# A change to a kernel

A Trainium2 kernel in Tile. Each change is traced through the code before it is run; then its result is given, and at the end why.

## The inputs

From the reference program:

~~~python
D_MODEL = 1024
BATCH = 1
SEQ = 512
DEPTH = 1
DN_HEADS = 4
DN_HEAD_DIM = 128
DN_WIDTH = DN_HEADS * DN_HEAD_DIM
CONV_WIDTH = 4
CHUNK = 64
SWA_HEADS = 8
SWA_KV_HEADS = 2
SWA_GROUP = SWA_HEADS // SWA_KV_HEADS
SWA_HEAD_DIM = 64
SWA_WIDTH = SWA_HEADS * SWA_HEAD_DIM
SWA_KV_WIDTH = SWA_KV_HEADS * SWA_HEAD_DIM
WINDOW = 128
MIX_WIDTH = DN_WIDTH + SWA_WIDTH
IN_SIZES = (3 * DN_WIDTH, DN_WIDTH, DN_HEADS, DN_HEADS, SWA_WIDTH, SWA_KV_WIDTH, SWA_KV_WIDTH)
IN_COLS = sum(IN_SIZES)
N_EXPERTS = 32
TOP_K = 4
D_FF = D_MODEL
SWIGLU_ALPHA = 1.702
SWIGLU_LIMIT = 7.0
MOE_BLOCK = 128
EPS = 1e-6
NEG = -1e30
kernel_name = 'hybrid_deltanet_swa_moe_adaln'
_drawn_inputs = setup_inputs
def setup_inputs(seed: int = 0) -> dict:
    key = jax.random.key(seed)
    ks = jax.random.split(key, 24)
    L = DEPTH
    def nrm(k, shape, scale):
        return jax.random.normal(k, shape, jnp.float32) * scale
    dt = jnp.exp(jax.random.uniform(ks[8], (L, DN_HEADS), jnp.float32,
                                    math.log(1e-3), math.log(1e-1)))
    return {
        'x': nrm(ks[0], (BATCH, SEQ, D_MODEL), 1.0),
        'c': nrm(ks[1], (BATCH, D_MODEL), 1.0),
        'w_ada': nrm(ks[2], (L, D_MODEL, 6 * D_MODEL), 0.5 * D_MODEL ** -0.5),
        'b_ada': nrm(ks[3], (L, 6 * D_MODEL), 0.02),
        'norm1_w': 1.0 + nrm(ks[4], (L, D_MODEL), 0.02),
        'w_in': nrm(ks[5], (L, D_MODEL, IN_COLS), D_MODEL ** -0.5),
        'conv_w': nrm(ks[6], (L, CONV_WIDTH, 3 * DN_WIDTH), CONV_WIDTH ** -0.5),
        'a_log': jnp.log(jax.random.uniform(ks[7], (L, DN_HEADS), jnp.float32, 1.0, 16.0)),
        'dt_bias': dt + jnp.log(-jnp.expm1(-dt)),
        'dn_norm_w': 1.0 + nrm(ks[9], (L, DN_HEAD_DIM), 0.02),
        'q_norm_w': 1.0 + nrm(ks[10], (L, SWA_HEAD_DIM), 0.02),
        'k_norm_w': 1.0 + nrm(ks[11], (L, SWA_HEAD_DIM), 0.02),
        'sinks': nrm(ks[12], (L, SWA_HEADS), 1.0),
        'w_out': nrm(ks[13], (L, MIX_WIDTH, D_MODEL), MIX_WIDTH ** -0.5),
        'norm2_w': 1.0 + nrm(ks[14], (L, D_MODEL), 0.02),
        'w_router': nrm(ks[15], (L, D_MODEL, N_EXPERTS), D_MODEL ** -0.5),
        'b_router': nrm(ks[16], (L, N_EXPERTS), 0.01),
        'w_up': nrm(ks[17], (L, N_EXPERTS, D_MODEL, 2 * D_FF), D_MODEL ** -0.5),
        'b_up': nrm(ks[18], (L, N_EXPERTS, 2 * D_FF), 0.01),
        'w_down': nrm(ks[19], (L, N_EXPERTS, D_FF, D_MODEL), D_FF ** -0.5),
        'b_down': nrm(ks[20], (L, N_EXPERTS, D_MODEL), 0.01),
    }
def setup_inputs(seed=0):
    import zlib
    import numpy as np
    out = dict(_drawn_inputs(seed))
    spreads = {}
    factors = {'norm1_w': 5.3,
     'dn_norm_w': 6.733,
     'q_norm_w': 8.0,
     'k_norm_w': 8.0,
     'sinks': 44.136,
     'norm2_w': 11.554,
     'b_router': 21.733,
     'b_up': 48.695,
     'b_down': 177.061}
    for name, (base, spread) in spreads.items():
        noise = np.random.default_rng([zlib.crc32(name.encode()), seed]).standard_normal(out[name].shape)
        drawn = base * np.exp(spread * noise) if base else spread * noise
        out[name] = jnp.asarray(drawn.astype(out[name].dtype))
    for name, factor in factors.items():
        out[name] = (out[name] * factor).astype(out[name].dtype)
    return out
~~~

## The kernel

This version passes the check below. Parts that the changes do not touch are left out, as marked.

~~~python
from collections import defaultdict
from contextlib import ExitStack
import numpy as np
import concourse.bass as bass
import concourse.tile as tile
from concourse import mybir
from concourse._compat import with_exitstack
F32 = mybir.dt.float32
F32R = mybir.dt.float32r
I32 = mybir.dt.int32
U32 = mybir.dt.uint32
AF = mybir.ActivationFunctionType
OP = mybir.AluOpType
AX = mybir.AxisListType
PSUM = bass.MemoryType.PSUM
DRAM = bass.MemoryType.DRAM
P = 128
D = 1024
T = 512
NT = T // P
KT = D // P
NE = 32
TOPK = 4
EPS = 1e-6
BIG = 1e33
RING = 3
RING2 = 9
RING3 = 3
RINGE = 1
OVQ = 17
THEN, THEN1 = 2, 6
RINGS = {"w": RING2, "r": RING, "v": RING3 - 1, "vy": 1, "e": RINGE}
SLACK = 0.1
CONV_END = "V"
PR = {"swa": 1, "conv": 5, "cend": 4, "in": 4, "late": 1, "z": 2, "load": 1, "yS": 7, "fin": 3, "rt": 4, "yT": 3, "rec": 1, "oout": 2}
UBANKS = 6
SLOT = 2048
ROWS = 640
CAP = 640
OVER = 128
SW = 256
NSTAT = 1
NB = [4] + [7, 5, 5, 4, 4, 4] + [3] * 9 + [2] * 14 + [1] * 2
NBMAX = max(NB)
SEQ = [4, 2, 3, 2, 4, 2, 2, 2, 3, 3, 3, 2, 4, 5, 2, 4, 3, 2, 2, 3, 2, 7, 2, 3, 3, 2, 5, 2, 2, 1, 3, 1]
ORDER = []
for _n in SEQ:
    ORDER.append(next(_r for _r in range(NE) if NB[_r] == _n and _r not in ORDER))
def _bonus(e):
    return np.where(e < NSTAT, 100000 * (NSTAT - e), 0)
LASTING = ("ID", "I64", "IOTA", "JADD64", "CAPR", "PIDX")
def _constants():
# ... lines 53 to 70 left out
    parts += [
# ... lines 72 to 81 left out
        ("KCOL", (NE - 1 - p % NE + _bonus(p % NE))[:, None]),
        ("CAPR", np.broadcast_to((32 * np.asarray(NB))[None, :], (P, NE))),
        ("RELM", np.where((rel >= 0) & (rel < 128), rel, BIG)),
    ]
# ... lines 86 to 93 left out
CST, COFF = _constants()
NLAST = sum(COFF[_n][1] for _n in LASTING)
def _ap(t, offset, dims):
    return bass.AP(tensor=t.tensor, offset=t.offset + offset, ap=[list(d) for d in dims])
class Flow:
    LAT = {"P": 0.12, "V": 0.2, "S": 0.2, "G": 0.2, "D": 2.5, "N": 0.0}
    def __init__(self, depth):
        self.depth, self.taken, self.back = depth, defaultdict(int), defaultdict(list)
        self.free, self.done, self.tasks, self.now = defaultdict(float), {}, [], 0.0
    def mark(self, *key):
        self.done[key] = self.now
    def give(self, *tags):
        for t in tags:
            self.back[t].append(self.now)
    def add(self, prio, gen):
        t = [prio, len(self.tasks), self.now, None, gen]
        self.tasks.append(t)
        self.step(t)
    def step(self, t):
        t[3] = next(t[4], None)
        while t[3] is not None and not isinstance(t[3][0], str):
            if not all(k in self.done for k in t[3]):
                return
            t[2] = max([t[2]] + [self.done[k] for k in t[3]])
            t[3] = next(t[4], None)
    def start(self, t):
        at = max(t[2], self.free[t[3][0][0]])
        for tag in t[3][2:]:
            n = self.taken[tag] - self.depth[tag]
            if n >= len(self.back[tag]):
                return None
            if n >= 0:
                at = max(at, sorted(self.back[tag])[n])
        return at
# ... lines 128 to 155 left out
def layer_kernel(ctx: ExitStack, tc: tile.TileContext, A, out, probe=None):
    nc = tc.nc
    V, S, G, TE = nc.vector, nc.scalar, nc.gpsimd, nc.tensor
    def see(name, ap):
        if probe is not None:
            probe(name, ap)
    def bc(ap, shape):
        return ap.to_broadcast(shape)
    const = ctx.enter_context(tc.tile_pool(name="const", bufs=1))
    ring = ctx.enter_context(tc.tile_pool(name="ring", reuse_waits="tile", bufs=RING))
    dram = ctx.enter_context(tc.tile_pool(name="dram", bufs=1, space=DRAM))
    def slot(name):
        return ring.tile([P, SLOT], F32, name=name, tag="r")
    mix = ExitStack()
    early = ExitStack()
    ce = early.enter_context(tc.tile_pool(name="ce", bufs=1, reuse_waits="tile"))
    me = early.enter_context(tc.tile_pool(name="me", reuse_waits="tile", bufs=2))
    first = ExitStack()
    ma = first.enter_context(tc.tile_pool(name="ma", reuse_waits="tile", bufs=3))
    mo = mix.enter_context(tc.tile_pool(name="mo", reuse_waits="tile", bufs=2, side="right"))
    mf = mix.enter_context(tc.tile_pool(name="mf", reuse_waits="tile", bufs=2, side="right"))
    mh = mix.enter_context(tc.tile_pool(name="mh", reuse_waits="tile", bufs=2, side="right"))
    mz = mix.enter_context(tc.tile_pool(name="mz", reuse_waits="tile", bufs=2, side="right"))
    ppD = mix.enter_context(tc.tile_pool(name="ppD", bufs=3, space=PSUM))
    ppO = mix.enter_context(tc.tile_pool(name="ppO", bufs=1, space=PSUM))
    ppS = mix.enter_context(tc.tile_pool(name="ppS", bufs=2, space=PSUM))
    ppA = mix.enter_context(tc.tile_pool(name="ppA", bufs=2, space=PSUM))
    def bank(tag, name):
        return {"a": ppA, "d": ppD, "s": ppS, "o": ppO}[tag].tile([P, 512], F32, name=name, tag=tag)
    def pool_of(tag):
        return {"z": mz, "h": mh, "oS": mo, "kv": mo}.get(tag, mf if tag in ("x", "cv", "sv", "hh") else me)
    def big(tag, name, bufs):
        return pool_of(tag).tile([P, 2048], F32, name=name, tag=tag, bufs=bufs)
    def wk(tag, name, bufs, n=T):
        return pool_of(tag).tile([P, n], F32, name=name, tag=tag, bufs=bufs)
# ... lines 191 to 193 left out
    cst = const.tile([P, NLAST], F32, name="cst")
    cse = ce.tile([P, CST.shape[1] - NLAST], F32, name="cse")
    def C(name, a=0, b=None):
        o, w = COFF[name]
        t, o = (cst, o) if o < NLAST else (cse, o - NLAST)
        return t[:, o + a:o + (w if b is None else b)]
# ... lines 200 to 216 left out
    small = ce.tile([P, 48], F32, name="small")
    for n, a, w in (("a_log", 0, 4), ("dt_bias", 4, 4), ("sinks", 8, 8), ("b_router", 16, 32)):
        G.dma_start(small[:, a:a + w], _ap(A[n], 0, [[0, P], [1, w]]))
    bada = me.tile([24, 256], F32, name="bada", bufs=1)
    G.dma_start(bada, b_ada.rearrange("o (r n) -> (o r) n", n=256))
    eps_t = ce.tile([P, 4], F32, name="eps_t")
# ... lines 223 to 225 left out
    TAGS = {"cv": 4, "hu": 3, "act": 3, "aT": 4}
    one = const.tile([P, 1], F32, name="one")
    V.memset(one, 1.0)
    def rsqrt(out_, in_, bias, scale):
        S.activation(out_, in_, AF.Ln, bias=bias, scale=scale)
        S.activation(out_, out_, AF.Exp, scale=-0.5)
    def rsqrt_exact(out_, in_, eps, scale, tmp):
        V.tensor_scalar(in_, in_, scale, eps, op0=OP.mult, op1=OP.add)
        S.activation(out_, in_, AF.Ln)
        S.activation(out_, out_, AF.Exp, scale=-0.5)
        V.tensor_tensor(tmp, out_, out_, op=OP.mult)
        V.scalar_tensor_tensor(tmp, tmp, -0.5, in_, op0=OP.mult, op1=OP.mult)
        V.scalar_tensor_tensor(out_, tmp, 1.5, out_, op0=OP.add, op1=OP.mult)
    cols = ce.tile([P, 83], F32, name="cols")
    def columns(t, a, n):
        ps = bank("d", "ps_rows")
        TE.transpose(ps[:, 0:n], t, ident[:n, :n])
        V.tensor_copy(cols[:, a:a + n], ps[:, 0:n])
    columns(rows0, 0, 8)
    state = {}
    def behind(late, early):
        tc.add_manual_dep(late.ins, early.ins.name,
                          mybir.DependencyInfo(mybir.DependencyClass.NoSync, mybir.DependencyReason.DATA), reason="order")
    def high(x_, hi):
        S.copy(hi.bitcast(F32R), x_)
    def low(x_, hi, lo, eng):
        eng.tensor_tensor(lo.bitcast(F32R), x_, hi, op=OP.subtract)
        return hi.bitcast(F32R), lo.bitcast(F32R)
    def split(x_, hi, lo, eng):
        high(x_, hi)
        return low(x_, hi, lo, eng)
    def mm3(acc, w, x_, start, stop):
        for q, (a, b) in enumerate(((0, 0), (0, 1), (1, 0))):
            TE.matmul(acc, lhsT=w[a], rhs=x_[b], start=start and q == 0, stop=stop and q == 2)
    cact = ce.tile([P, 8], F32, name="cact")
    def silu_c():
        S.activation(cact, cols[:, 0:8], AF.Exp, scale=-1.0)
        V.tensor_scalar(cact, cact, 1.0, None, op0=OP.add)
        V.reciprocal(cact, cact)
        V.tensor_tensor(cact, cact, cols[:, 0:8], op=OP.mult)
    rstd = ce.tile([P, 3, NT], F32, name="rstd")
    ss1 = ce.tile([P, 2, NT], F32, name="ss1")
# ... lines 268 to 286 left out
    sc1 = ce.tile([P, 2, 8], F32, name="sc1")
    a1 = ce.tile([P, 8], F32, name="a1")
# ... lines 289 to 292 left out
    def weigh(acc, w, k):
        if k:
            V.scalar_tensor_tensor(acc, w, cact[:, k:k + 1], acc, op0=OP.mult, op1=OP.add)
        else:
            V.tensor_scalar(acc, w, cact[:, 0:1], None, op0=OP.mult)
    zt = [big("z", "sw", 2) for _ in range(2)]
    swt = [t[:, :1536].rearrange("p (i n) -> p i n", n=768) for t in zt]
    av = ce.tile([P, NT, 8], F32, name="av")
# ... lines 301 to 304 left out
    def fetch(k):
        w = {0: lambda n: big("l1", n, 1), 4: slot}.get(k, lambda n: ma.tile([P, SLOT], F32, name=n, tag="a"))("wa")
        acc[k] = w = w.rearrange("p (k r n) -> p k r n", r=2, n=P)
        for r in range(2):
            nc.sync.dma_start(w[:, :, r], adv[:, :, D * r + P * k:D * r + P * k + P])
        if k % 2 == 0:
            raw[k // 2] = slot("wt")[:, :1552].rearrange("p (k n) -> p k n", n=776)
            nc.sync.dma_start(raw[k // 2], wiv[:, k:k + 2, 2048:2824])
            wl[k // 2] = (big("l", "wl", 3) if k < 6 else big("l1", "wl", 1))[:, :1552].rearrange("p (k n) -> p k n", n=776)
    def weigh_block(k, a, b):
        for q in range(a, b):
            weigh(acc[k][:, 0], acc[k][:, q], q)
    def sum_rows(k):
        for r in range(2):
            TE.matmul(pm[:, 2 * k + r:2 * k + r + 1], lhsT=acc[k][:, 0, r], rhs=one, start=True, stop=True)
    def modulate(k):
        V.tensor_tensor(sc1[:, :, k], pm[:, 2 * k:2 * k + 2], cols[:, 16:32].rearrange("p (r k) -> p r k", r=2)[:, :, k], op=OP.add)
        V.scalar_tensor_tensor(a1[:, k:k + 1], sc1[:, 1, k:k + 1], 1.0, cols[:, 8 + k:9 + k], op0=OP.add, op1=OP.mult)
        hm[k] = wk("cv", "hm", 4)
        S.activation(hm[k], hT[k], AF.Identity, bias=sc1[:, 0, k:k + 1], scale=a1[:, k:k + 1])
    def tok_mm(i, k):
        for acc_, n0, n1, j, n in ((tq[i], 8, 520, 0, 1), (tkv[i // 2][:, 256 * (i % 2):256 * (i % 2) + 256], 520, 776, i % 2, 2)):
            mm3(acc_, [h[:, P * i:P * i + P] for h in hx[k]], [w[:, n0:n1] for w in wtok[k]],
                k == 0 and j == 0, k == KT - 1 and j == n - 1)
    def win_half(t, lo, hf, eng):
        hs = slice(D * hf, D * hf + D)
        h, l = split(t[:, hs], wk("x", "wih", 4, D), lo[:, hs], eng)
        return [(h[:, 256 * k:256 * k + 256], l[:, 256 * k:256 * k + 256]) for k in range(4)]
# ... lines 333 to 340 left out
    with tc.manual_schedule(engines={nc.vector.engine, nc.scalar.engine, nc.tensor.engine}):
        for k in range(KT + 1):
# ... lines 343 to 352 left out
            if k < KT:
# ... lines 354 to 357 left out
                if k == 3:
                    w0 = ma.tile([P, SLOT], F32, name="wi", tag="a")
# ... lines 360 to 370 left out
    def tv(n):
        return 0.09 + 0.001 * n
    def ts(n):
        return 0.17 + 0.00073 * n
    def tg_(n):
        return 0.2 + 0.002 * n
    gb = ce.tile([P, NT, 2, 4], F32, name="gb")
    ea = ce.tile([P, 4], F32, name="ea")
    xa = ce.tile([P, NT, 4], F32, name="xa")
    mn = ce.tile([P, NT, 4], F32, name="mn")
    be = ce.tile([P, NT, 4], F32, name="be")
    gP = ce.tile([P, 2, 2, 8], F32, name="gP")
    egc = ce.tile([P, 2, 8], F32, name="egc")
    ekd = ce.tile([P, 2, 8], F32, name="ekd")
    dec = ce.tile([P, 2, 2, 8], F32, name="dec")
# ... lines 386 to 403 left out
        S.activation(mn, mn, AF.Ln, bias=one1)
# ... lines 405 to 407 left out
        V.scalar_tensor_tensor(xa, xa, 0.0, mn, op0=OP.max, op1=OP.add)
        V.scalar_tensor_tensor(gb[:, :, 0, :], xa, -1.0, bc(ea[:, None, :], [P, NT, 4]), op0=OP.mult, op1=OP.mult)
        V.tensor_scalar(be, be, 1.0, None, op0=OP.add)
# ... lines 411 to 439 left out
    def sigmoid(a, e):
        yield "S", ts(T)
        S.activation(e, a, AF.Abs)
        yield "S", ts(T)
        S.activation(e, e, AF.Exp, scale=-1.0)
        yield "S", ts(T)
        S.activation(e, e, AF.Ln, bias=one1)
        yield "V", tv(T)
        V.scalar_tensor_tensor(e, a, 0.0, e, op0=OP.min, op1=OP.subtract)
        yield "S", ts(T)
        S.activation(e, e, AF.Exp)
# ... lines 451 to 469 left out
    def project(c0, j):
        a = None
        for k in range(KT):
            yield [("win", c0, k // 4)]
            yield ("P", 0.66) + (("a",) if k == 0 else ())
            if a is None:
                a = bank("a", "ps_ch")
            mm3(a, [w[:, P * j:P * j + P] for w in wins[c0, k // 4][k]], hx[k], k == 0, k == KT - 1)
        return a
    def conv_end(a, ct, dst, key):
        def tap(i):
            return cols[:, 32 + 12 * i + ct:33 + 12 * i + ct]
        yield "S", ts(T), "cv"
        y = wk("cv", "cv", 4)
        S.activation(y, a, AF.Copy, scale=tap(3))
# ... lines 485 to 508 left out
    def gate_end(a, h):
        yield "N", 0.0, "cv"
        e = wk("cv", "sg", 4)
        yield from sigmoid(a, e)
        yield "V", tv(T)
        V.scalar_tensor_tensor(state["zT"][:, h, :], a, cols[:, 80:81], e, op0=OP.mult, op1=OP.mult)
        flow.give("a", "cv")
        flow.mark("z", h)
    def gate(p, prio):
        yield [("values", 2, 1)]
        if p == 0:
            state["zT"] = big("z", "zT", 2).rearrange("p (h t) -> p h t", t=T)
        for j in range(2):
            a = yield from project(1536 + 256 * p, j)
            flow.add(prio, gate_end(a, 2 * p + j))
        flow.give("x", "x", "r")
        flow.mark("zmm", p)
    modd = dram.tile([4, D], F32, name="modd")
    g2s = const.tile([P, 256], F32, name="g2s")
    lw = {}
    def late_loads():
        spare = [t[:, D * q:D * q + D] for t in (oSt, state["LL"]) for q in range(2)]
        for r in range(2, 6):
            for k in range(KT):
                yield "D&", 1.5, "lp"
                n = (KT * r + k) % 6
                lw[r, k] = spare[n] if n < 4 else lp.tile([P, D], F32, name="wl", tag="a", bufs=2)
                nc.sync.dma_start(lw[r, k], adv[:, k, D * r:D * r + D])
                flow.mark("lw", r, k)
# ... lines 538 to 565 left out
    kS = const.tile([P, T], F32, name="kS")
    ssq = ce.tile([P, NT, 10], F32, name="ssq")
    rq = ce.tile([P, NT, 10], F32, name="rq")
    rt = ce.tile([P, NT, 10], F32, name="rt")
    qS, po = {}, {}
    def newton(out_, in_, eps, scale, tmp):
        yield "V", 0.15
        V.tensor_scalar(in_, in_, scale, eps, op0=OP.mult, op1=OP.add)
        yield "S", 0.45
        S.activation(out_, in_, AF.Ln)
        S.activation(out_, out_, AF.Exp, scale=-0.5)
        yield "V", 0.45
        V.tensor_tensor(tmp, out_, out_, op=OP.mult)
        V.scalar_tensor_tensor(tmp, tmp, -0.5, in_, op0=OP.mult, op1=OP.mult)
        V.scalar_tensor_tensor(out_, tmp, 1.5, out_, op0=OP.add, op1=OP.mult)
# ... lines 581 to 593 left out
    def swa_heads(i):
# ... lines 595 to 614 left out
        qS[i] = lp.tile([P, 4, P], F32, name="qS", bufs=2)
# ... lines 616 to 621 left out
    def swa_weights(i, kv):
# ... lines 623 to 626 left out
        L = state["LL"][:, 1024 * kv:1024 * kv + 1024].rearrange("p (h k) -> p h k", k=256)
# ... lines 628 to 643 left out
        mx, nm, den, es = (me.tile([P, 4], F32, name=f"sm{q}") for q in range(4))
# ... lines 645 to 656 left out
        V.tensor_tensor(den, den, es, op=OP.add)
# ... lines 658 to 664 left out
    def swa_values(i, kv):
        yield [("weights", i, kv)] + ([("values", i, 0)] if kv else [])
        L = state["LL"][:, 1024 * kv:1024 * kv + 1024].rearrange("p (h k) -> p h k", k=256)
        kts = range(0 if i else 1, 2)
        for kt in kts:
# ... lines 670 to 691 left out
    def flat(t):
        return t.rearrange("p n c -> p (n c)")
    def col3(t, n, m):
        return bc(t[:, :, None], [P, n, m])
    def mat(name):
        return ml.tile([P, 8, 64], F32, name=name, tag="m", bufs=7)
    def pairs(dst, lhs, rhs):
        for n in range(8):
            for hp in range(2):
                o = slice(64 * hp, 64 * hp + 64)
                TE.matmul(dst[o, 64 * n:64 * n + 64], lhsT=lhs[o, n, :], rhs=rhs(o, n), start=True, stop=True)
    U64, ST64, I64 = (bc(C(n)[:, None, :], [P, 8, 64]) for n in ("U64", "ST64", "I64"))
    LV = [bc(C(f"LV{i}")[:, None, :], [P, 8, 64]) for i in range(6)]
    Vt, Kg, Kd, aq, Am, XTs = {}, {}, {}, {}, {}, {}
    nrm = ce.tile([P, 6, 2, 8], F32, name="nrm")
    M = 8 * 64
# ... lines 708 to 738 left out
        V.tensor_scalar(rqp, rqp, EPS, float(P), op0=OP.add, op1=OP.mult)
        flow.give("d")
        flow.mark("rq", p)
    def decay(p):
# ... lines 743 to 750 left out
        TE.matmul(pD, lhsT=C("USTR"), rhs=flat(Gm), start=True, stop=True)
        flow.give("m")
        yield "S", ts(M), "m"
        E = mat("E")
# ... lines 755 to 763 left out
        aq[p] = ml.tile([P, 8, 64], F32, name=f"aq{p}", bufs=1)
# ... lines 765 to 826 left out
    def levels(p):
        for i in range(1, 6):
            if i > 2:
                yield [("Y", p, i - 2)]
            yield [("A", p)]
            yield "G", tg_(M), "m"
            BT = state["BT", p, i] = mat("BT")
            G.tensor_tensor(BT, Am[p], LV[i], op=OP.mult)
            flow.mark("BT", p, i)
        flow.give("m")
    def flipped(X, name):
        yield "P", 1.0, "d"
        pt = bank("d", "ps_XT")
        pairs(pt, X, lambda o, n: ident[o, o])
        yield "S", ts(M), "m"
        XT = mat(name)
        S.copy(flat(XT), pt)
        flow.give("d")
        return XT
    def again(p, i, X):
        state["XT"] = yield from flipped(X, "XT")
        flow.mark("XT", p, i)
    def inverse(p):
        yield [("A", p)]
        yield "V", tv(M), "m"
        XT = mat("XT")
        V.tensor_tensor(XT, Am[p], LV[0], op=OP.mult)
        yield "V", tv(M)
        V.tensor_tensor(XT, XT, I64, op=OP.add)
# ... lines 856 to 859 left out
        X = mat("X")
        S.copy(flat(X), pX)
        flow.give("d")
        for i in range(1, 6):
# ... lines 864 to 866 left out
            BT = state["BT", p, i]
# ... lines 868 to 871 left out
            Y = mat("Y")
# ... lines 873 to 885 left out
            if i < 5:
# ... lines 887 to 890 left out
                X = X2
            flow.give("m", "m")
            XT = XT2
# ... lines 894 to 927 left out
    g2p = const.tile([P, 512], F32, name="g2p")
    h2d = dram.tile([ROWS, D], F32, name="h2d")
    ted = dram.tile([2 * NE * CAP, 1], F32, name="ted")
    sums = const.tile([P, 2, NT, NE], F32, name="sums")
    gsa, ohs = sums[:, 0], sums[:, 1]
    oha = kS.rearrange("p (i k e) -> p i k e", k=TOPK, e=NE)
    slots = const.tile([P, NT, 3, TOPK], F32, name="slots")
    ten = const.tile([P, SW], F32, name="ten")
    def modulation(*names):
        gm = big("hh", "gm", 2)
        for q, n in enumerate(names):
            r = ("g1", "s2", "a2", "g2").index(n)
            yield [("late", r + 2)]
            bcv[n] = gm[:, D * q:D * q + D]
            yield "D&", 1.5
            nc.sync.dma_start(bcv[n], bc(modd[r:r + 1], [P, D]))
            flow.mark(n)
# ... lines 945 to 1016 left out
    def out_delta(i):
        yield [("wod",), ("yS", i), ("oT", 2 * i + 1)]
        for hf in range(2):
            a = None
            for j in range(4):
                yield ("P", 0.86) + (("a",) if j == 0 else ())
                if a is None:
                    a = bank("a", "ps_y")
                TE.matmul(a, lhsT=state["oT"][:, j, P * i:P * i + P], rhs=wo[4 + j][:, 512 * hf:512 * hf + 512],
                          start=(j == 0), stop=(j == 3))
            flow.add(PR["rt"] - 1, out_end(i, hf, a))
    def out_end(i, hf, a):
        yield "V", tv(T), "cv"
        tmp = wk("cv", "yt", 4)
        V.tensor_tensor(tmp, a, bcv["g1"][:, 512 * hf:512 * hf + 512], op=OP.mult)
        flow.give("a")
        yield "V", tv(T)
        yv = y1[i][hf]
        V.tensor_tensor(yv, yv, tmp, op=OP.add)
        flow.give("cv")
        flow.mark("y", i, hf)
# ... lines 1038 to 1053 left out
    def router_bias():
        yield [("wr",), ("s2",)]
        s2c = ce.tile([P, KT], F32, name="s2c")
        state["sb"] = sb = ce.tile([P, NE], F32, name="sb")
# ... lines 1058 to 1093 left out
    def rooms():
        yield [("oT", 7)]
        if "room" not in state:
            state["room"] = True
            t = big("z", "room", 2)
            spare.extend([[t[:, 512 * q:512 * q + 512] for q in (0, 1)], [t[:, 512 * q:512 * q + 512] for q in (2, 3)]])
        yield "N", 0.0, "room"
        return spare.pop(0)
    def leave(room):
        spare.append(room)
        flow.give("room")
    def route(i):
# ... lines 1106 to 1153 left out
        ix = ce.tile([P, 8], U32, name="ix", bufs=2)
        si4 = ce.tile([P, TOPK], I32, name="si4", bufs=2)
# ... lines 1156 to 1168 left out
        TE.matmul(pos, lhsT=C("LT"), rhs=ohs[:, i], start=(i == 0), stop=True)
# ... lines 1170 to 1193 left out
    def finish(i):
# ... lines 1195 to 1206 left out
        yield "S", 0.3
        S.copy(gT, pg[:3 * NE, 0:P])
        flow.give("s")
        for hf in range(2):
# ... lines 1211 to 1225 left out
    def recur():
        yield [("in", 0), ("in", 1)] + [("late", r) for r in range(2, 6)] + [("values", 3, 1)]
        once.close()
        state["ml2"] = ml2 = early.enter_context(tc.tile_pool(name="ml2", bufs=2, reuse_waits="tile"))
        state["oT"] = big("z", "oT", 2).rearrange("p (h t) -> p h t", t=T)
        Sst = None
        for n in range(8):
            vn = ml2.tile([P, 2, P], F32, name="vn", bufs=3)
# ... lines 1234 to 1251 left out
            if n < 7:
                Snew = ml2.tile([P, 4, P], F32, name="Sst")
# ... lines 1254 to 1271 left out
    def output(n, vn, Sst):
# ... lines 1273 to 1287 left out
        on = ml2.tile([P, 2, P], F32, name="on")
        yield "S", ts(256)
        S.copy(on, pA[:, 0:256].rearrange("p (q e) -> p q e", e=P))
        if n:
            for p in range(2):
# ... lines 1293 to 1295 left out
        ssd = ml2.tile([P, 2], F32, name="ssd")
        osq = ml2.tile([P, 2, P], F32, name="osq")
# ... lines 1298 to 1306 left out
        S.activation(ssd, ssd, AF.Exp, scale=-0.5)
# ... lines 1308 to 1319 left out
        flow.mark("oT", n)
    ex = ce.tile([P, 3, NE], F32, name="ex")
    kr, perm = (ex[:, q] for q in (0, 1))
    cnt, er = (const.tile([P, NE], F32, name=n) for n in ("cnt", "er"))
    ec = const.tile([P, 8], F32, name="ec")
    eri = const.tile([NE, NE], I32, name="eri")
    ngr = (32 * NBMAX + P - 1) // P
    gi = const.tile([P, ngr, NE], I32, name="gi")
    pieces = ((64, NBMAX // 2), (32, (NBMAX + 1) // 2))
    si = {w: const.tile([P, n, NE], I32, name=f"si{w}") for w, n in pieces}
    sg = {w: const.tile([P, n, NE], F32, name=f"sg{w}") for w, n in pieces}
    permc = ex[:, 1:3].rearrange("p c e -> p (c e)")
    def ranks():
# ... lines 1333 to 1352 left out
        yield "P", 0.3, "d"
        pe = bank("d", "ps_er")
        TE.matmul(pe[:NE, 0:NE], lhsT=bc(C("PIDX")[:NE], [NE, NE]), rhs=perm[:NE], start=True, stop=True)
        TE.matmul(pe[:NE, NE:2 * NE], lhsT=bc(ec[:NE, 1:2], [NE, NE]), rhs=perm[:NE], start=True, stop=True)
        yield "S", 0.5
        S.copy(eri, pe[:NE, 0:NE])
        S.copy(er[:NE], pe[:NE, 0:NE])
        S.copy(cnt[:NE], pe[:NE, NE:2 * NE])
        flow.give("d")
    def places():
        yield [("perm",)] + [("ten", i) for i in range(NT)]
        yield "P", 0.5, "d"
        pgi = bank("d", "ps_gi")
        for g in range(ngr):
            TE.matmul(pgi[:, NE * g:NE * g + NE], lhsT=ten[:, P * g:P * g + P], rhs=perm, start=True, stop=True)
        yield "V", 0.2
        V.tensor_scalar(gi.rearrange("p g e -> p (g e)"), pgi[:, :NE * ngr], C("ROWT"), None, op0=OP.add)
        flow.give("d")
        for w, n in pieces:
            yield "P", 0.9, "d"
            pv = bank("d", "ps_sl")[:, :2 * n * NE].rearrange("p (b c e) -> p b c e", c=2, e=NE)
            for b in range(n):
                for j in range(P // w):
                    TE.matmul(pv[w * j:w * j + w, b].rearrange("p c e -> p (c e)"), lhsT=ten[:, 64 * b:64 * b + w], rhs=permc,
                              start=True, stop=True)
            yield "S", 0.2
            S.copy(sg[w], pv[:, :, 1])
            yield "V", 0.6
            for b in range(n):
                V.tensor_scalar(si[w][:, b], pv[:, b, 0], float(P // w), C("JROW%d" % w, b % 2, b % 2 + 1), op0=OP.mult, op1=OP.add)
            flow.give("d")
    first.close()
    ml = early.enter_context(tc.tile_pool(name="ml", bufs=2, reuse_waits="tile"))
    once = ExitStack()
    lp = once.enter_context(tc.tile_pool(name="lp", reuse_waits="tile", bufs=1))
    n2q = lp.tile([P, 256], F32, name="n2q")
    G.dma_start(n2q, _ap(A["norm2_w"], 0, [[256, 4], [0, 32], [1, 256]]))
    state["LL"] = big("l1", "LL", 1)
    with tc.manual_schedule(engines={nc.vector.engine, nc.scalar.engine, nc.tensor.engine, nc.gpsimd.engine, nc.sync.engine}):
        columns(rows2, 32, 51)
        for i in range(NT):
            (V.tensor_copy if i % 2 else S.copy)(swt[i // 2][:, i % 2, 0:512], tq[i])
        for i in range(2):
            (V.tensor_copy if i % 2 else S.copy)(swt[i][:, :, 512:768], tkv[i].rearrange("p (i n) -> p i n", n=256))
        def chain(*tasks):
            for t in tasks:
                yield from t
        def swa():
            flow.add(PR["swa"], swa_norms())
            for i in range(NT):
                flow.add(PR["swa"], swa_heads(i))
                for kv in range(2):
                    flow.add(PR["swa"], swa_weights(i, kv))
                    flow.add(PR["swa"] - 1, swa_values(i, kv))
            yield [("norms",)]
# ... lines 1408 to 1416 left out
        for p in range(2):
            for f in (lengths, decay, turned, inverse, levels):
                flow.add(PR["in"] + (f is levels), f(p))
        flow.add(PR["swa"], swa())
        flow.add(1, late_loads())
# ... lines 1422 to 1436 left out
    ringe = ctx.enter_context(tc.tile_pool(name="ringe", bufs=RINGE, reuse_waits="tile"))
    ring2 = ctx.enter_context(tc.tile_pool(name="ring2", bufs=RING2, reuse_waits="tile"))
    w_up, b_up, w_down = A["w_up"], A["b_up"], A["w_down"]
    state.update(chunk=0)
    def units(n):
        return [(64 * q, 64) for q in range(n // 2)] + [(32 * (n - 1), 32)] * (n % 2)
    def widths(n):
        return sorted({w for _, w in units(n)}, reverse=True)
    rings = [(ring2, "w")] * RING2 + [(ring, "r")] * RING + [(None, "v")] * RING3 + [(ringe, "e")] * RINGE
    def wslot():
        pool, tag = rings[state["chunk"] % len(rings)]
        state["chunk"] += 1
        return pool.tile([P, SLOT], F32, name="we", tag=tag, bufs=RINGS[tag])
    def load_bias(e, n, b):
        bu = b_up[0, e:e + 1] if isinstance(e, int) else b_up[0, bass.ds(e, 1)]
        for w in widths(n):
            bv = bu.rearrange("o (h j n) -> (o j) h n", h=2, j=P // w)
            bt = b[w].rearrange("(j q r) (h n) -> j q r h n", q=w // 32, r=32, h=2)
            for q in range(w // 32):
                nc.sync.dma_start(bt[:, q, 0], bv)
    def weights_of(e):
        if isinstance(e, int):
            return w_up[0, e], w_down[0, e]
        return tuple(w[0, bass.ds(e, 1)].rearrange("o r n -> (o r) n") for w in (w_up, w_down))
    def load_up(up, then=None, at=0):
        wu = []
        for k in range(KT):
            if k == at and then is not None:
                then()
            t = wslot()
            nc.sync.dma_start(t, up[P * k:P * k + P])
            wu.append(t.rearrange("p (h n) -> p h n", h=2))
        return wu
    def load_down(dn):
        wd = []
        for kt in range(0, KT, 2):
            t = wslot().rearrange("p (f n) -> p f n", n=D)
            nc.sync.dma_start(t, dn[P * kt:P * kt + 256].rearrange("(f p) n -> p f n", p=P))
            wd += [t[:, 0], t[:, 1]]
        return wd
    ahead = weights_of(ORDER[0])
    ahead = (load_up(ahead[0]), load_down(ahead[1]))
# ... lines 1479 to 1484 left out
    def room_for(name, bufs=1):
        return ctx.enter_context(tc.tile_pool(name=name, bufs=bufs, side="right", reuse_waits="tile"))
    ringo, hup, actp, moe, aTp, ringy, moel, misc = (room_for(n) for n in ("ringo", "hu", "act", "moe", "aT", "ringy", "moel", "misc"))
    rings[RING2 + RING:-RINGE] = [(ringo, "v")] * (RING3 - 1) + [(ringy, "vy")]
    bias = [{w: misc.tile([P, 16 * w], F32, name=f"bias{w}{q}") for w in (32, 64)} for q in range(2)]
# ... lines 1490 to 1492 left out
    pU = ctx.enter_context(tc.tile_pool(name="pU", bufs=UBANKS, space=PSUM, reuse_waits="tile"))
    pT_ = ctx.enter_context(tc.tile_pool(name="pT", bufs=2, space=PSUM, reuse_waits="tile"))
    def gather(n, gidx):
        xs = []
        for g in range((n + 3) // 4):
            rows_ = 32 * min(4, n - 4 * g)
            xg = moe.tile([P, D], F32, name="xg", bufs=3)
            xs.append((xg, rows_))
            state["gather"] = G.indirect_dma_start(
                out=xg[:rows_], out_offset=None, in_=h2d, in_offset=bass.IndirectOffsetOnAxis(ap=gidx(g)[:rows_], axis=0))
        return xs
    def turn(xs):
        xT = []
        for xg, rows_ in xs:
            xt_ = moe.tile([P, KT, P], F32, name="xTe", bufs=3)
            for hf in range(2):
                pt = pT_.tile([P, 512], F32, name="ps_xTe", tag="t").rearrange("p (k t) -> p k t", t=P)
                for k in range(4):
                    TE.transpose(pt[:, k, :rows_], xg[:rows_, 512 * hf + P * k:512 * hf + P * k + P], ident[:rows_, :rows_])
                state["turned", hf] = (S.copy if hf else V.tensor_copy)(xt_[:, 4 * hf:4 * hf + 4, :rows_], pt[:, :, :rows_])
            xT.append(xt_)
        return xT
    def spread_bias(n, b):
        bbs = {}
        for w in widths(n):
            bbs[w] = misc.tile([P, 2, 8 * w], F32, name=f"bb{w}", bufs=1)
            V.stream_shuffle(bbs[w].rearrange("p h n -> p (h n)"), b[w], [0] * 32)
        return bbs
    def passes(n):
        out_, banks = [[]], 0
        for u in units(n):
            if banks + u[1] // 32 > UBANKS - 1:
                out_.append([])
                banks = 0
            out_[-1].append(u)
            banks += u[1] // 32
        return out_
    def turns(us, z):
        return us if z % 2 == 0 else us[::-1]
    def up_pass(us, wu, xT, at):
        pu = {u: [pU.tile([P, 512], F32, name="ps_up", tag="u") for _ in range(u[1] // 32)] for u in us}
        for k in range(KT):
            for f in at.pop(k, ()):
                f()
            for u in turns(us, k):
                s0, w = u
                m = 8 * w
                lhsT = xT[s0 // P][:, k, s0 % P:s0 % P + w]
                for q, t in enumerate(pu[u]):
                    for j in range(P // w):
                        rhs = wu[k][:, q, m * j:m * j + m] if w == 64 else wu[k][:, :, m * j:m * j + m]
                        TE.matmul(t[w * j:w * j + w], lhsT=lhsT, rhs=rhs, start=(k == 0), stop=(k == KT - 1))
        return pu
    def swiglu(u, pu, bbs):
        w = u[1]
        m = 8 * w
        pg, pl = pu if w == 64 else (pu[0][:, 0:m], pu[0][:, m:2 * m])
        g, sgm = (hup.tile([P, 512], F32, name="hu", bufs=TAGS["hu"])[:, 0:m] for _ in range(2))
        l = actp.tile([P, 512], F32, name="act", bufs=TAGS["act"])[:, 0:m]
        V.tensor_tensor(g, pg, bbs[w][:, 0], op=OP.add)
        V.tensor_scalar(g, g, 7.0, None, op0=OP.min)
        S.activation(sgm, g, AF.Sigmoid, scale=1.702)
        V.tensor_tensor(l, pl, bbs[w][:, 1], op=OP.add)
        V.tensor_scalar(l, l, 7.0, -7.0, op0=OP.min, op1=OP.max)
        V.tensor_tensor(g, g, sgm, op=OP.mult)
        V.scalar_tensor_tensor(l, l, 1.0, g, op0=OP.add, op1=OP.mult)
        return l
    def turn_act(u, l):
        m = 8 * u[1]
        pt = pT_.tile([P, 512], F32, name="ps_aT", tag="t")
        for a in range(0, m, P):
            TE.transpose(pt[:, a:a + P], l[:, a:a + P], ident)
        t = aTp.tile([P, 512], F32, name="aT", bufs=TAGS["aT"])
        S.copy(t[:, 0:m], pt[:, 0:m])
        return t.rearrange("p (f t) -> p f t", t=P)
    def down(us, wd, aT):
        py = {u: pU.tile([P, 512], F32, name="ps_dn", tag="u") for u in us}
        for kt in range(KT):
            for u in turns(us, kt):
                w = u[1]
                m, nf = 8 * w, w // 16
                for j in range(P // w):
                    TE.matmul(py[u][w * j:w * j + w, 0:m], lhsT=aT[u][:, kt % nf, w * (kt // nf):w * (kt // nf) + w],
                              rhs=wd[kt][:, m * j:m * j + m], start=(kt == 0), stop=(kt == KT - 1))
        return py
    def put(u, py, sidx, gate):
        m = 8 * u[1]
        yv = moel.tile([P, 512], F32, name="yv", bufs=3)[:, 0:m]
        V.scalar_tensor_tensor(yv, py[:, 0:m], gate, gate2[u[1]], op0=OP.mult, op1=OP.mult)
        G.indirect_dma_start(out=outv[u[1]], out_offset=bass.IndirectOffsetOnAxis(ap=sidx, axis=0),
                             in_=yv, in_offset=None, compute_op=OP.add)
    lstd = dram.tile([NE, 3], I32, name="lstd")
    ntot = const.tile([1, 1], I32, name="ntot")
    tedv = ted.rearrange("(e s) c -> e (s c)", s=CAP)
    def overflow_list():
        te2 = sums.rearrange("p c i e -> p (c i e)")
        for i in range(NT):
            pt = pT_.tile([P, 512], F32, name="ps_te", tag="t")
            pay = hup.tile([P, 512], F32, name="pay", tag="hu", bufs=TAGS["hu"])
            table(i, SW, pay[:, 0:256], [lambda: hup.tile([P, 512], F32, name="sel", tag="hu", bufs=TAGS["hu"])] * 2, pt[:, 0:SW])
# ... lines 1593 to 1597 left out
        pt = pT_.tile([P, 512], F32, name="ps_te2", tag="t")
        for q, t in enumerate((ten, te2)):
            TE.matmul(pt[:64, SW * q:SW * q + SW], lhsT=C("I64"), rhs=t[:, 0:SW], start=True, stop=True)
        te3 = aTp.tile([P, 512], F32, name="te3", tag="aT", bufs=TAGS["aT"])
# ... lines 1602 to 1606 left out
        te4 = aTp.tile([P, 512], F32, name="te4", tag="aT", bufs=TAGS["aT"])
# ... lines 1608 to 1610 left out
        yield
        ta = hup.tile([P, 512], F32, name="ov", tag="hu", bufs=TAGS["hu"])
        tv = ta[:NE].rearrange("p (q e) -> p q e", e=NE)
        ov, nov, cumi, oh_, cm, tri = (tv[:, q] for q in range(8, 14))
        w = ec[:NE]
        V.tensor_tensor(ov, cnt[:NE], C("CAPR")[:NE], op=OP.subtract)
        V.memset(nov, 0.0)
        for m in range((T - 32 + OVER - 1) // OVER):
            V.scalar_tensor_tensor(nov, ov, float(OVER * m), nov, op0=OP.is_gt, op1=OP.add)
        pn = pT_.tile([P, 512], F32, name="ps_nov", tag="t")
        TE.transpose(pn[:NE, 0:NE], nov, ident[:NE, :NE])
        V.tensor_copy(cm, pn[:NE, 0:NE])
        V.tensor_scalar(tri, C("IOTA")[:NE, 0:NE], C("PIDX")[:NE], None, op0=OP.is_ge)
        TE.matmul(pn[:NE, NE:2 * NE], lhsT=cm, rhs=tri, start=True, stop=True)
        V.tensor_copy(cumi, pn[:NE, NE:2 * NE])
        V.tensor_scalar(oh_, cumi, C("PIDX")[:NE], None, op0=OP.is_le)
        V.tensor_reduce(w[:, 3:4], oh_, axis=AX.X, op=OP.add)
        V.tensor_tensor(oh_, oh_, cumi, op=OP.mult)
        V.tensor_reduce(w[:, 4:5], oh_, axis=AX.X, op=OP.max)
        V.tensor_tensor(w[:, 4:5], C("PIDX")[:NE], w[:, 4:5], op=OP.subtract)
        V.tensor_scalar(oh_, C("IOTA")[:NE, 0:NE], w[:, 3:4], None, op0=OP.is_equal)
        V.tensor_tensor(nov, oh_, er[:NE], op=OP.mult)
        V.tensor_reduce(w[:, 5:6], nov, axis=AX.X, op=OP.add)
        V.tensor_tensor(nov, oh_, C("CAPR")[:NE], op=OP.mult)
        V.tensor_reduce(w[:, 6:7], nov, axis=AX.X, op=OP.add)
        V.scalar_tensor_tensor(w[:, 6:7], w[:, 4:5], float(OVER), w[:, 6:7], op0=OP.mult, op1=OP.add)
        V.scalar_tensor_tensor(w[:, 6:7], w[:, 5:6], float(CAP), w[:, 6:7], op0=OP.mult, op1=OP.add)
        V.tensor_scalar(w[:, 7:8], w[:, 6:7], float(NE * CAP), None, op0=OP.add)
        lst = const.tile([NE, 3], I32, name="lst")
        V.tensor_copy(lst, w[:, 5:8])
        V.tensor_copy(ntot, cumi[0:1, NE - 1:NE])
        G.dma_start(lstd, lst)
    down_of = {0: ahead[1]}
    second = const.tile([1, 1], I32, name="second")
    def fetch_up(q):
        r = ORDER[q]
        e = nc.sync.value_load(second if q == 1 else eri[0:1, r:r + 1], min_val=0, max_val=NE - 1)
        def then():
            for p in range(q) if q == 1 else ():
                load_bias(ORDER[p], NB[ORDER[p]], bias[p % 2])
            load_bias(e, NB[r], bias[q % 2])
        ws = weights_of(e)
        wu = load_up(ws[0], then, THEN if q > 1 else THEN1)
        if q > 1:
            down_of[q - 1] = load_down(state["dn"])
        state["dn"] = ws[1]
        return wu
    def rows_of(q):
        r = ORDER[q]
        return gather(NB[r], lambda g: gi[:, g, r:r + 1])
    overflow = overflow_list()
    with tc.manual_schedule(engines={nc.sync.engine, nc.tensor.engine, nc.vector.engine, nc.scalar.engine}):
        xs = {0: rows_of(0)}
        behind(G.tensor_copy(second, eri[0:1, ORDER[1]:ORDER[1] + 1]), state["gather"])
        ups = {0: ahead[0], 1: fetch_up(1)}
        xs[1] = rows_of(1)
        xT = {0: turn(xs.pop(0))}
        for d in stores[-2:]:
            behind(d, state["turned", 1])
        bbs = {0: spread_bias(NB[ORDER[0]], bias[0])}
        acts, pend = {}, []
        for q in range(NE + 1):
            if q < NE:
                r = ORDER[q]
                def turn_acts():
                    for p, u, l in pend:
                        acts.setdefault(p, {})[u] = turn_act(u, l)
                    pend.clear()
                def turn_next():
                    if q + 1 < NE:
                        xT[q + 1] = turn(xs.pop(q + 1))
                    if q + 2 < NE:
                        xs[q + 2] = rows_of(q + 2)
                if 1 < q + 1 < NE:
                    ups[q + 1] = fetch_up(q + 1)
                elif q + 1 == NE:
                    down_of[q] = load_down(state["dn"])
                for z, us in enumerate(passes(NB[r])):
                    pu = up_pass(us, ups[q], xT[q], {2: [turn_acts], 5: [turn_next] if z == 0 else []})
                    for u in us:
                        pend.append((q, u, swiglu(u, pu[u], bbs[q])))
                xT.pop(q), ups.pop(q), bbs.pop(q)
                if q >= OVQ:
                    next(overflow, None)
            else:
                turn_acts()
            if q:
                r = ORDER[q - 1]
                us = units(NB[r])
                py = down(us, down_of.pop(q - 1), acts.pop(q - 1))
                for u in us:
                    put(u, py[u], si[u[1]][:, u[0] // 64, r:r + 1], sg[u[1]][:, u[0] // 64, r:r + 1])
            if q + 1 < NE:
                bbs[q + 1] = spread_bias(NB[ORDER[q + 1]], bias[(q + 1) % 2])
    total = nc.values_load(ntot, min_val=0, max_val=NE - 1)
    with tc.For_i(0, total, 1) as it:
        l1 = misc.tile([1, 3], I32, name="l1", bufs=1)
        nc.sync.dma_start(l1, lstd[bass.ds(it, 1)])
        e = nc.sync.value_load(l1[0:1, 0:1], min_val=0, max_val=NE - 1)
        rows2 = [nc.sync.value_load(l1[0:1, 1 + q:2 + q], min_val=q * NE * CAP, max_val=(q + 1) * NE * CAP - OVER) for q in range(2)]
        tk, tg = (ted[bass.ds(v, OVER)] for v in rows2)
        ts = misc.tile([P, 1], F32, name="ts", bufs=1)
        nc.sync.dma_start(ts[:OVER], tk)
        gx = misc.tile([P, 1], I32, name="gx", bufs=1)
        V.tensor_copy(gx[:OVER], ts[:OVER])
        sl = misc.tile([P, 2, 2], F32, name="sl", bufs=1)
        for j in range(2):
            for q, t in enumerate((tk, tg)):
                nc.sync.dma_start(sl[64 * j:64 * j + 64, q, :, None], t.rearrange("(b t) c -> t b c", t=64))
        sx = misc.tile([P, 2], I32, name="sx", bufs=1)
        V.tensor_scalar(sx, sl[:, 0], 2.0, C("JADD64"), op0=OP.mult, op1=OP.add)
        load_bias(e, OVER // 32, bias[0])
        wu, wd = weights_of(e)
        wu, wd = load_up(wu), load_down(wd)
        bo, xo, us = spread_bias(OVER // 32, bias[0]), turn(gather(OVER // 32, lambda g: gx)), units(OVER // 32)
        pu = up_pass(us, wu, xo, {})
        py = down(us, wd, {u: turn_act(u, swiglu(u, pu[u], bo)) for u in us})
        for u in us:
            put(u, py[u], sx[:, u[0] // 64:u[0] // 64 + 1], sl[:, 1, u[0] // 64:u[0] // 64 + 1])
_INS = ["x", "c", "w_ada", "b_ada", "norm1_w", "w_in", "conv_w", "a_log", "dt_bias", "dn_norm_w", "q_norm_w", "k_norm_w",
        "sinks", "w_out", "norm2_w", "w_router", "b_router", "w_up", "b_up", "w_down", "b_down"]
def kernel(**inputs):
    import concourse.bacc as bacc
    from concourse.bass_utils import run_bass_kernel_spmd
    nc = bacc.Bacc("TRN2", target_bir_lowering=False, num_devices=1)
    arrays = {f"in_{n}_dram": np.ascontiguousarray(inputs[n]) for n in _INS}
    arrays["in_cst_dram"] = CST
    aps = {n: nc.dram_tensor(f"in_{n}_dram", arrays[f"in_{n}_dram"].shape, mybir.dt.from_np(arrays[f"in_{n}_dram"].dtype),
                             kind="ExternalInput").ap() for n in _INS + ["cst"]}
    out = nc.dram_tensor("out_0_dram", (ROWS, D), F32, kind="ExternalOutput").ap()
    with tile.TileContext(nc) as tc:
        layer_kernel(tc, aps, out)
    r = run_bass_kernel_spmd(nc, [arrays], core_ids=[0])
    return r.results[0]["out_0_dram"][:T].reshape(1, T, D)
~~~

## The check

Each version is built for the chip and then run in the instruction-level simulator with its race detector on. The run must end, and the outputs must be finite and agree with the reference within bounds. A version can fail by a data race, a semaphore race, a deadlock, NaN or inf, wrong values, a read of memory that it has not written, or a refusal by the build. The simulator fills memory that was never written with NaN and refuses most reads of bytes that still belong to an earlier tile. Tile gives a tile its slot at its first write; tiles of one tag take their slots in the order in which the code first writes them, while other ready work may be reordered; a deadlock over slots is found when the kernel is built. The race detector takes semaphore waits and drains, with what follows from them, as order. Queue order serves between TensorE's matmuls and transposes, except in the row-tile case below; on another engine it does not order a compute instruction's write after an earlier compute instruction's read, whatever the distance. It also counts as data races, when nothing orders them, two engines on one PSUM bank and 32-partition quadrant, reads included; two matmuls from different row tiles of one tiling mode into one bank and quadrant; and two Pool instructions in which different Q7 cores both read or both write the same 16 partitions, the cores being counted from each operand's start partition. A wait on an engine's compute instruction covers its earlier compute instructions. Most reads of SBUF or PSUM bytes last written under another tensor's name are refused, padding included.

## Change 1, to the kernel above

~~~diff
--- before.py
+++ after.py
@@ -1,5 +1,5 @@
 from collections import defaultdict
-from contextlib import ExitStack
+from contextlib import ExitStack, nullcontext
 import numpy as np
 import concourse.bass as bass
 import concourse.tile as tile
@@ -1320,9 +1320,10 @@
         flow.mark("oT", n)
     ex = ce.tile([P, 3, NE], F32, name="ex")
     kr, perm = (ex[:, q] for q in (0, 1))
-    cnt, er = (const.tile([P, NE], F32, name=n) for n in ("cnt", "er"))
+    cnt = const.tile([P, NE], F32, name="cnt")
     ec = const.tile([P, 8], F32, name="ec")
     eri = const.tile([NE, NE], I32, name="eri")
+    cnti = const.tile([NE, NE], I32, name="cnti")
     ngr = (32 * NBMAX + P - 1) // P
     gi = const.tile([P, ngr, NE], I32, name="gi")
     pieces = ((64, NBMAX // 2), (32, (NBMAX + 1) // 2))
@@ -1356,7 +1357,7 @@
         TE.matmul(pe[:NE, NE:2 * NE], lhsT=bc(ec[:NE, 1:2], [NE, NE]), rhs=perm[:NE], start=True, stop=True)
         yield "S", 0.5
         S.copy(eri, pe[:NE, 0:NE])
-        S.copy(er[:NE], pe[:NE, 0:NE])
+        S.copy(cnti, pe[:NE, NE:2 * NE])
         S.copy(cnt[:NE], pe[:NE, NE:2 * NE])
         flow.give("d")
     def places():
@@ -1529,7 +1530,9 @@
         return out_
     def turns(us, z):
         return us if z % 2 == 0 else us[::-1]
-    def up_pass(us, wu, xT, at):
+    def held(u, count, k):
+        return nullcontext() if u[0] == 0 or count is None or k in (0, KT - 1) else tc.If(count > u[0])
+    def up_pass(us, wu, xT, at, count=None):
         pu = {u: [pU.tile([P, 512], F32, name="ps_up", tag="u") for _ in range(u[1] // 32)] for u in us}
         for k in range(KT):
             for f in at.pop(k, ()):
@@ -1538,10 +1541,11 @@
                 s0, w = u
                 m = 8 * w
                 lhsT = xT[s0 // P][:, k, s0 % P:s0 % P + w]
-                for q, t in enumerate(pu[u]):
-                    for j in range(P // w):
-                        rhs = wu[k][:, q, m * j:m * j + m] if w == 64 else wu[k][:, :, m * j:m * j + m]
-                        TE.matmul(t[w * j:w * j + w], lhsT=lhsT, rhs=rhs, start=(k == 0), stop=(k == KT - 1))
+                with held(u, count, k):
+                    for q, t in enumerate(pu[u]):
+                        for j in range(P // w):
+                            rhs = wu[k][:, q, m * j:m * j + m] if w == 64 else wu[k][:, :, m * j:m * j + m]
+                            TE.matmul(t[w * j:w * j + w], lhsT=lhsT, rhs=rhs, start=(k == 0), stop=(k == KT - 1))
         return pu
     def swiglu(u, pu, bbs):
         w = u[1]
@@ -1565,15 +1569,16 @@
         t = aTp.tile([P, 512], F32, name="aT", bufs=TAGS["aT"])
         S.copy(t[:, 0:m], pt[:, 0:m])
         return t.rearrange("p (f t) -> p f t", t=P)
-    def down(us, wd, aT):
+    def down(us, wd, aT, count=None):
         py = {u: pU.tile([P, 512], F32, name="ps_dn", tag="u") for u in us}
         for kt in range(KT):
             for u in turns(us, kt):
                 w = u[1]
                 m, nf = 8 * w, w // 16
-                for j in range(P // w):
-                    TE.matmul(py[u][w * j:w * j + w, 0:m], lhsT=aT[u][:, kt % nf, w * (kt // nf):w * (kt // nf) + w],
-                              rhs=wd[kt][:, m * j:m * j + m], start=(kt == 0), stop=(kt == KT - 1))
+                with held(u, count, kt):
+                    for j in range(P // w):
+                        TE.matmul(py[u][w * j:w * j + w, 0:m], lhsT=aT[u][:, kt % nf, w * (kt // nf):w * (kt // nf) + w],
+                                  rhs=wd[kt][:, m * j:m * j + m], start=(kt == 0), stop=(kt == KT - 1))
         return py
     def put(u, py, sidx, gate):
         m = 8 * u[1]
@@ -1611,7 +1616,7 @@
         yield
         ta = hup.tile([P, 512], F32, name="ov", tag="hu", bufs=TAGS["hu"])
         tv = ta[:NE].rearrange("p (q e) -> p q e", e=NE)
-        ov, nov, cumi, oh_, cm, tri = (tv[:, q] for q in range(8, 14))
+        ov, nov, cumi, oh_, cm, tri, er = (tv[:, q] for q in range(8, 15))
         w = ec[:NE]
         V.tensor_tensor(ov, cnt[:NE], C("CAPR")[:NE], op=OP.subtract)
         V.memset(nov, 0.0)
@@ -1629,7 +1634,8 @@
         V.tensor_reduce(w[:, 4:5], oh_, axis=AX.X, op=OP.max)
         V.tensor_tensor(w[:, 4:5], C("PIDX")[:NE], w[:, 4:5], op=OP.subtract)
         V.tensor_scalar(oh_, C("IOTA")[:NE, 0:NE], w[:, 3:4], None, op0=OP.is_equal)
-        V.tensor_tensor(nov, oh_, er[:NE], op=OP.mult)
+        V.tensor_copy(er, eri)
+        V.tensor_tensor(nov, oh_, er, op=OP.mult)
         V.tensor_reduce(w[:, 5:6], nov, axis=AX.X, op=OP.add)
         V.tensor_tensor(nov, oh_, C("CAPR")[:NE], op=OP.mult)
         V.tensor_reduce(w[:, 6:7], nov, axis=AX.X, op=OP.add)
@@ -1668,10 +1674,11 @@
         for d in stores[-2:]:
             behind(d, state["turned", 1])
         bbs = {0: spread_bias(NB[ORDER[0]], bias[0])}
-        acts, pend = {}, []
+        acts, pend, counts = {}, [], {}
         for q in range(NE + 1):
             if q < NE:
                 r = ORDER[q]
+                counts[q] = TE.value_load(cnti[0:1, r:r + 1], min_val=0, max_val=T) if len(units(NB[r])) > 1 else None
                 def turn_acts():
                     for p, u, l in pend:
                         acts.setdefault(p, {})[u] = turn_act(u, l)
@@ -1686,7 +1693,7 @@
                 elif q + 1 == NE:
                     down_of[q] = load_down(state["dn"])
                 for z, us in enumerate(passes(NB[r])):
-                    pu = up_pass(us, ups[q], xT[q], {2: [turn_acts], 5: [turn_next] if z == 0 else []})
+                    pu = up_pass(us, ups[q], xT[q], {2: [turn_acts], 5: [turn_next] if z == 0 else []}, counts[q])
                     for u in us:
                         pend.append((q, u, swiglu(u, pu[u], bbs[q])))
                 xT.pop(q), ups.pop(q), bbs.pop(q)
@@ -1697,7 +1704,7 @@
             if q:
                 r = ORDER[q - 1]
                 us = units(NB[r])
-                py = down(us, down_of.pop(q - 1), acts.pop(q - 1))
+                py = down(us, down_of.pop(q - 1), acts.pop(q - 1), counts.pop(q - 1))
                 for u in us:
                     put(u, py[u], si[u[1]][:, u[0] // 64, r:r + 1], sg[u[1]][:, u[0] // 64, r:r + 1])
             if q + 1 < NE:
~~~

### Trace

1. The diff, hunk by hunk.
- Import of `nullcontext`.
- `er` leaves the `const` pool; `cnt` stays; new `cnti` [32, 32] I32 in `const`.
- In `ranks`, `S.copy(cnti, pe[:NE, NE:2 * NE])` replaces the `er` copy; same "d" bank.
- New `held(u, count, k)`; `up_pass` gains `count`.
- The up matmuls into `pu[u]` (pool `pU`, tag "u") go inside `held`.
- The down matmuls into `py[u]` (tag "u") go inside `held`.
- `er` becomes `tv[:, 14]` of the tile `ta` (tag "hu").
- `V.tensor_copy(er, eri)` comes before the product with `oh_`.
- `counts` dict; `TE.value_load(cnti[0:1, r:r + 1], ...)` per expert; passed to `up_pass` and `down`.

2. `const` space. `er` held 32 × 4 = 128 bytes per partition; `cnti` holds 128 bytes per partition. The pool does not grow.

3. `cnti` write. The source is `pe[:NE, 32:64]`, written by the second matmul into `pe`. ScalarE reads PSUM in fp32 and writes I32 to SBUF, both element-aligned. Its neighbours on ScalarE write `eri` and `cnt`, different tiles, and all three only read `pe`. It stands before `flow.give("d")`. All 32 × 32 elements are written, so `cnti[0:1, r]` is defined for r = 0..31 before the expert loop. Counts are whole numbers up to 512, exact in the conversion and inside `max_val=T`.

4. New `er`. `tv` is `ta[:32]` seen as 16 groups of 32 columns; group 14 is columns 448..479, inside 512 and apart from groups 8..13. `V.tensor_copy(er, eri)` writes all of it just before `V.tensor_tensor(nov, oh_, er, ...)` reads it; Tile tracks that read-after-write. Both inputs start at partition 0. Values 0..31 convert exactly. Does another line read the old `er`? Parts of `ranks`, `table` and `overflow_list` are left out; no printed line does.

5. Which units are guarded? `units(4)` = (0,64), (64,64). `units(2)` = (0,64) and `units(1)` = (0,32), so their count is None. `units(3)` = (0,64), (64,32). `units(5)` adds (128,32) after two 64s. `units(7)` = (0,64), (64,64), (128,64), (192,32). From `NB`: four ranks of 4, one of 7, two of 5, nine of 3. Guarded units: 4 + 3 + 4 + 9 = 20. Each has k = 1..6 guarded in up and in down: 20 × 12 = 240 `tc.If` blocks, and 16 register loads.

6. Trips by hand. q = 0: `SEQ[0]` = 4, r = 0, one pass of 4 banks; (64,64) is guarded by `count > 64`. q = 1: n = 2, no guard. q = 2: n = 3, r = 7, guard `count > 64`. q = 21: n = 7, r = 1; `passes` gives [(0,64), (64,64)] and [(128,64), (192,32)], thresholds 64, 128, 192. q = 31: n = 1, None. q = 32: `counts.pop(31)` finds the None stored. Every q < 32 stores a key, so each pop succeeds. The overflow loop passes no count and gets `nullcontext` throughout.

7. Does a skipped block break accumulation? `k in (0, KT - 1)` keeps the `start` and `stop` matmuls outside every guard. The Trainium skill, "PSUM — Partial Sum Buffer", states that a first matmul clears the written-bits of its bank only on the quadrants it writes, then overwrites. The k = 0 matmuls write `t[w*j:w*j+w]` for all j, so 128 partitions are covered, and k = 7 adds onto set bits. `swiglu` reads written, finite data. In `down`, kt = 0 writes `py[u][.., 0:m]` and `put` reads `py[:, 0:m]`. No unwritten PSUM is read on either branch.

8. Do partial sums reach the output? With count ≤ u[0], rows u[0].. of that expert hold no token. `put` scales by `gate` and adds at `sidx`. Those rows were already computed and scattered in the passing code with values that belong to no token, so the tables must either zero or divert them; `out` has 640 rows and only 512 are returned. `table` is left out. The change replaces one finite meaningless value by another: `g` and `l` are clamped at 7, and a two-term sum is finite. Boundary: count = 65 gives 65 > 64, taken, and row 64 is the one token; count = 64 skips, and rows 0..63 lie in unit (0,64). Is column r the right count? `cnt` is compared with `CAPR` = 32·`NB` column by column, so columns are ranks, and `cnti` copies the same PSUM columns. The lines producing `ec[:, 1]` are left out.

9. Slots and branches. `pu` and `py` get their slots at k = 0, outside any guard; `at.pop(k, ())` runs `turn_acts` and `turn_next` before the `with`, so no tile is allocated or first written inside a block. The blocks hold TensorE matmuls only. Their reads are `xT`, `wu[k]`, `aT`, `wd[kt]`, all from outside. An If block is scheduled as one unit, with nothing interleaved. For a guarded unit, `wu[k]` also has an unguarded reader when (0,·) is in the same pass. In the second pass of n = 7, (128,64) and (192,32) read `wu[k]` after pass one read it. On even k, `turns` puts the guarded unit last, so the final reader of ring slot `wu[2]`, `wu[4]`, `wu[6]` sits inside a block. The refill of that slot by `nc.sync.dma_start` must wait on it on both branches. On odd k the guarded unit comes first, so the wait for the load of `wu[1]` falls at the block. No semaphore is written by hand; Tile generates all of them and offers `If` without `Else` as a legal form.

10. Cycle over slots? At q, `fetch_up(q + 1)` is written before `up_pass(q)`. The ring has 9 + 3 + 3 + 1 = 16 slots; a trip takes 8 + 4 = 12. Some of those loads wait for readers inside the blocks of expert q. If a block merely orders TensorE, the order of matmuls is unchanged and no cycle appears. If a block held back the SyncE or VectorE streams as well, a load traced earlier would stand before a block that it waits for. `tc.manual_schedule` keeps those four engines in written order. The printed blocks contain no instruction of another engine. This suspicion stays open.

11. Registers. `counts[q]` is loaded at trip q and last used in `down` at trip q + 1, so two are live at once on TensorE. The condition is held by the one engine that has work in the blocks. The load reads SBUF written by ScalarE long before, a dependency Tile tracks.

12. Weighing. Steps 2 to 8 close on printed lines: no unwritten read, no NaN, and no partial sum for a real token. No fault is certain from the code. Possible ones, in the order met: a build refusal or slot deadlock from 240 blocks inside the manual schedule (step 10); then a race on ring-slot reuse after a skipped block (step 9). The riskiest new access is `rhs = wu[k]...` inside `with held(u, count, k)`, whose ordering is left to Tile; the PSUM side is closed by `k in (0, KT - 1)`. The forecast is a pass, at moderate confidence.

Verdict before the run: it passes the check (chance of passing: 50 in 100).

### Result

The version passed the check.

## Why change 1 passed

A near version read memory that it had not written, or went out of bounds:

~~~text
RuntimeError: Attempt to read data for psum tensor ps_up_4144 (id: 240) accessed memory that's potentially conflicting with
  - ps_bd_4017 (line 184, id: 234)
~~~

From that version to this one:

~~~diff
--- before.py
+++ after.py
@@ -1531,6 +1531,6 @@
     def turns(us, z):
         return us if z % 2 == 0 else us[::-1]
-    def held(u, count):
-        return nullcontext() if u[0] == 0 or count is None else tc.If(count > u[0])
+    def held(u, count, k):
+        return nullcontext() if u[0] == 0 or count is None or k in (0, KT - 1) else tc.If(count > u[0])
     def up_pass(us, wu, xT, at, count=None):
         pu = {u: [pU.tile([P, 512], F32, name="ps_up", tag="u") for _ in range(u[1] // 32)] for u in us}
@@ -1542,5 +1542,5 @@
                 m = 8 * w
                 lhsT = xT[s0 // P][:, k, s0 % P:s0 % P + w]
-                with held(u, count):
+                with held(u, count, k):
                     for q, t in enumerate(pu[u]):
                         for j in range(P // w):
@@ -1576,5 +1576,5 @@
                 w = u[1]
                 m, nf = 8 * w, w // 16
-                with held(u, count):
+                with held(u, count, kt):
                     for j in range(P // w):
                         TE.matmul(py[u][w * j:w * j + w, 0:m], lhsT=aT[u][:, kt % nf, w * (kt // nf):w * (kt // nf) + w],
~~~

The change holds because every PSUM tile of tag "u" is written outside any `tc.If` before it is read. The weak place is an empty unit: with count ≤ `u[0]` the guarded matmuls are skipped, yet `swiglu` still reads `pu[u]` and `put` still reads `py[u]`, both unguarded. The clause `k in (0, KT - 1)` in `held` keeps the `start` and `stop` matmuls on every path, so k = 0 writes all 128 partitions of each tile under its own name.

The near version's `held(u, count)` guarded all eight k. A skipped unit's `ps_up` tile was never written, and the read, likely `V.tensor_tensor(g, pg, bbs[w][:, 0], op=OP.add)`, met bytes still belonging to `ps_bd_4017`, an earlier tile at that address. The rule comes from the check, and the message shows a case of it: most reads of bytes last written under another tensor's name are refused. `down` has the same gap for `ps_dn`; that failure is not run. The unchanged kernel was protected by having no guard.

The Trainium skill, "PSUM — Partial Sum Buffer", states that a first matmul clears the written-bits and overwrites, so k = 7 adds onto defined data. Whether k = 0 alone suffices: not run. The partial sums fall on rows without a token, and the values agreed in the simulator; the chip is not run.

The trace in hindsight. Step 7 decided it, naming `k in (0, KT - 1)`. Recounted: 4 + 3 + 4 + 9 = 20 guarded units, 240 blocks, 16 loads. The result settles, for the build and the simulator, step 10's doubt about blocks inside `tc.manual_schedule`, step 9's ring-slot reuse and step 11's registers. The near message shows that at least one unit is skipped on these inputs, so that branch was exercised. Step 8 rested on the left-out `table` and the producer of `ec[:, 1]`; step 4 on unprinted readers of `er`. Step 12 ranked the `wu[k]` read riskiest, while the near failure lay on the PSUM side.

To carry over. When matmuls of an accumulation group are put under a runtime `tc.If` while the readers of the PSUM tile stay outside it, follow the skipped branch and check that an unguarded `start` matmul writes every byte those readers take, and that the `stop` matmul is unguarded too, as with `k in (0, KT - 1)` here. Then check that the partial sums land only on rows the output ignores.
